# A change to a kernel

A Trainium2 kernel in Tile for eight cores. Each change is traced through the code before it is run; then its result is given, and at the end why.

## The inputs

From the reference program:

~~~python
D_MODEL = 2048
BATCH = 1
SEQ = 512
DEPTH = 1
DIFF_HEADS = 8
DIFF_D = 64
NSA_HEADS = 8
NSA_KV = 2
NSA_GROUP = NSA_HEADS // NSA_KV
NSA_DK = 128
NSA_DV = 128
CMP_LEN = 32
CMP_STRIDE = 16
CMP_HIDDEN = 256
SLC_LEN = 64
SLC_TOPK = 16
WINDOW = 512
N_BUCKETS = 32
MAX_DISTANCE = 128
D_FF = 5632
CONV_W = 3
Q_BLOCK = 128
EPS = 1e-6
NEG = -1e30
FORCE = 1e30
TINY = 1e-30
DIFF_QK = DIFF_HEADS * 2 * DIFF_D
DIFF_V = DIFF_HEADS * 2 * DIFF_D
NSA_Q = NSA_HEADS * NSA_DK
NSA_K = NSA_KV * NSA_DK
NSA_V = NSA_KV * NSA_DV
N_GATES = NSA_HEADS * 3
SPLIT_SIZES = (DIFF_QK, DIFF_QK, DIFF_V, NSA_Q, NSA_K, NSA_V, NSA_K, NSA_V, NSA_K, NSA_V, N_GATES)
IN_COLS = 2 * DIFF_QK + DIFF_V + NSA_Q + 3 * (NSA_K + NSA_V) + N_GATES
MIX_WIDTH = DIFF_HEADS * 2 * DIFF_D + NSA_HEADS * NSA_DV
kernel_name = 'hybrid_diffattn_nsa_convglu_block'
_drawn_inputs = setup_float32
def setup_float32(seed: int = 0) -> dict:
    key = jax.random.key(0)
    ks = jax.random.split(key, 24)
    f32 = jnp.float32
    def nrm(k, shape, scale):
        return jax.random.normal(k, shape, f32) * scale
    def gain(k, shape):
        return 1.0 + 0.05 * jax.random.normal(k, shape, f32)
    return {
        'x': nrm(ks[0], (BATCH, SEQ, D_MODEL), 1.0),
        'pre_mix_norm': gain(ks[1], (DEPTH, D_MODEL)),
        'w_in': nrm(ks[2], (DEPTH, D_MODEL, IN_COLS), D_MODEL ** -0.5),
        'lambda_q1': nrm(ks[3], (DEPTH, DIFF_D), 0.1),
        'lambda_k1': nrm(ks[4], (DEPTH, DIFF_D), 0.1),
        'lambda_q2': nrm(ks[5], (DEPTH, DIFF_D), 0.1),
        'lambda_k2': nrm(ks[6], (DEPTH, DIFF_D), 0.1),
        'diff_subln': gain(ks[7], (DEPTH, 2 * DIFF_D)),
        'cmp_pos_k': nrm(ks[8], (DEPTH, CMP_LEN, NSA_DK), 0.1),
        'cmp_pos_v': nrm(ks[9], (DEPTH, CMP_LEN, NSA_DV), 0.1),
        'cmp_k_w1': nrm(ks[10], (DEPTH, CMP_LEN * NSA_DK, CMP_HIDDEN), (CMP_LEN * NSA_DK) ** -0.5),
        'cmp_k_w2': nrm(ks[11], (DEPTH, CMP_HIDDEN, NSA_DK), CMP_HIDDEN ** -0.5),
        'cmp_v_w1': nrm(ks[12], (DEPTH, CMP_LEN * NSA_DV, CMP_HIDDEN), (CMP_LEN * NSA_DV) ** -0.5),
        'cmp_v_w2': nrm(ks[13], (DEPTH, CMP_HIDDEN, NSA_DV), CMP_HIDDEN ** -0.5),
        'rel_bias': nrm(ks[14], (N_BUCKETS, DIFF_HEADS + NSA_HEADS), 0.5),
        'w_out': nrm(ks[15], (DEPTH, MIX_WIDTH, D_MODEL), MIX_WIDTH ** -0.5),
        'post_mix_norm': gain(ks[16], (DEPTH, D_MODEL)),
        'pre_ffn_norm': gain(ks[17], (DEPTH, D_MODEL)),
        'w_up': nrm(ks[18], (DEPTH, D_MODEL, 2 * D_FF), D_MODEL ** -0.5),
        'conv_w': nrm(ks[19], (DEPTH, CONV_W, 2 * D_FF), CONV_W ** -0.5),
        'conv_b': nrm(ks[20], (DEPTH, 2 * D_FF), 0.01),
        'w_down': nrm(ks[21], (DEPTH, D_FF, D_MODEL), D_FF ** -0.5),
        'post_ffn_norm': gain(ks[22], (DEPTH, D_MODEL)),
    }
def setup_float32(seed=0):
    import zlib
    import numpy as np
    out = dict(_drawn_inputs(seed))
    spreads = {}
    factors = {'lambda_q2': 8.0, 'cmp_pos_k': 8.0, 'conv_b': 6.92}
    for name, (base, spread) in spreads.items():
        noise = np.random.default_rng([zlib.crc32(name.encode()), seed]).standard_normal(out[name].shape)
        drawn = base * np.exp(spread * noise) if base else spread * noise
        out[name] = __import__('jax').numpy.asarray(drawn.astype(out[name].dtype))
    for name, factor in factors.items():
        out[name] = (out[name] * factor).astype(out[name].dtype)
    return out
def setup_inputs():
    return {k: jnp.asarray(v).astype(jnp.bfloat16) for k, v in setup_float32(0).items()}
~~~

## The kernel

This version passes the check below. Parts that the changes do not touch are left out, as marked.

~~~python
import math
import numpy as np
import ml_dtypes
import concourse.bass as bass
from concourse import mybir
BF = mybir.dt.bfloat16
F32 = mybir.dt.float32
AF = mybir.ActivationFunctionType
OP = mybir.AluOpType
AX = mybir.AxisListType
GROUPS = [list(range(8))]
ALL = ("core_a", "core_b", "hbm")
# ... lines 13 to 18 stand in the diff
class _Sched:
    HOP = 0.12
    def __init__(self, cap):
        self.cap, self.ops = cap, []
    def op(self, eng, dur, fn, r=(), w=(), h=(), rank=0, lat=0.0):
        engs = eng if isinstance(eng, tuple) else (eng,)
        durs = dur if isinstance(dur, tuple) else (dur,) * len(engs)
        self.ops.append(dict(engs=engs, durs=durs, fn=fn, r=r, w=w, h=h, rank=rank, lat=lat, seq=len(self.ops)))
    def order(self, sources, hold):
# ... lines 28 to 45 left out
        while todo:
# ... lines 47 to 52 left out
            while started:
                started = False
                for o in sorted(todo, key=lambda o: (o["rank"], o["seq"])):
                    pe = o["engs"][0] == "P"
                    if any(avail.get(k, 1e9) - (self.HOP if pe and k in writer and writer[k]["engs"][0] == "P" else 0.0) > now + 1e-9 for k in o["need"]):
# ... lines 58 to 74 left out
                    o["start"], o["eng"] = now, o["engs"][i]
# ... lines 76 to 112 left out
def kernel(tc, ins, outs):
# ... lines 114 to 124 left out
    def ag(dst, src, pattern, stream):
        with tc.collective(replica_groups=GROUPS, shared_outs=[dst], sems=1, stream=stream) as cc:
            (recv,) = cc.sems
            inc = cc.remote_dma_broadcast_einops(dst, src, remote_sem=recv, repeat=pattern)
# ... lines 129 to 132 left out
    with es:
# ... lines 134 to 141 left out
        pid = nc.sync.partition_id()
# ... lines 143 to 151 left out
        onesf = per.tile([128, 128], F32, name="onesf")
        mhalf = per.tile([128, 4], F32, name="mhalf")
        wout = per.tile([128, 16, 256], BF, name="wout")
        wu = per.tile([128, 16, 1408], BF, name="wu")
        xres = per.tile([128, 4, 256], BF, name="xres")
# ... lines 157 to 173 left out
        ssx = per.tile([128, 4], F32, name="ssx")
        rs = per.tile([128, 4], F32, name="rs")
# ... lines 176 to 187 left out
        B = {"x2": p2a.tile([128, 4, 256], F32, name="x2"),
             "mixA": [p2a.tile([128, 8, 2, 128], BF, name="mixA%d" % t) for t in range(4)],
             "stA": [p2a.tile([128, 8, 4], F32, name="stA%d" % t) for t in range(4)]}
        p1b = pb_.enter_context(tc.sbuf_pool(name="p1b", bufs=1, side="right"))
        E = mybir.EngineType
        with tc.manual_schedule(engines={E.PE, E.DVE, E.Activation, E.SP}):
# ... lines 194 to 223 left out
            def load_w(dst, c0, n, k0, k1, src0):
                nc.sync.dma_start(
                    out=dst[:, k0:k1, c0:c0 + n],
                    in_=w_in[0, k0 * 128:k1 * 128, bass.ds(src0, n)].rearrange("(k p) c -> p k c", p=128))
            cmp_col = 4096 + (r4 // 2) * 256 + grp * 128
            swa_col = 4608 + r4 * 256 + grp * 128
            for k0, k1 in ((0, 2), (2, 4), (4, 8), (8, 12), (12, 16)):
                load_w(wA, 0, 128, k0, k1, cmp_col)
                load_w(wA, 128, 128, k0, k1, swa_col)
        def w1_load(nm):
            for h in range(4):
                nc.sync.dma_start(out=w1[:, h * 4:h * 4 + 4, :], in_=ins[nm][0, h * 512:h * 512 + 512, :].rearrange("(l p) h -> p l h", p=128))
        with tc.If((pid // 2) % 2 == 0) as cmp_:
# ... lines 237 to 239 left out
        with tc.manual_schedule(engines={E.PE, E.DVE, E.Activation, E.SP}):
            gpid = nc.gpsimd.partition_id()
            nc.vector.memset(tabs[32:33, :], NEG)
            nc.gpsimd.dma_start(out=tabs[0:32, 0:1], in_=ins["rel_bias"][:, bass.ds(gpid, 1)])
            nc.gpsimd.dma_start(out=tabs[0:32, 1:2], in_=ins["rel_bias"][:, bass.ds(gpid + 8, 1)])
            nc.gpsimd.dma_start(out=onehot[:], in_=onehot_d[:, :])
            nc.gpsimd.dma_start(out=identf[:], in_=identf_d[:, :])
            nc.gpsimd.dma_start(out=prow[0:32, :], in_=ins["cmp_pos_k"][0])
            nc.gpsimd.dma_start(out=prow[32:64, :], in_=ins["cmp_pos_v"][0])
            nc.gpsimd.dma_start(out=flip[:], in_=flip_d[:, :])
            for i, nm in enumerate(("lambda_q1", "lambda_k1", "lambda_q2", "lambda_k2")):
                nc.gpsimd.dma_start(out=lamv[:, i, :], in_=ins[nm][0:1, :].broadcast_to([128, 64]))
            for (dst, src) in ((crow[:, 0:3, :], ins["conv_w"][0]), (crow[:, 3:4, :], ins["conv_b"])):
                s3 = src.rearrange("j (a c) -> j a c", a=2)
                for a in range(2):
                    nc.gpsimd.dma_start(out=dst[a * 5:a * 5 + 5], in_=s3[:, a, bass.ds(gpid * 704, 640)].rearrange("j (i p) -> i j p", p=128))
                nc.gpsimd.dma_start(out=dst[10:11].rearrange("i j (a p) -> i j a p", a=2), in_=s3[:, :, bass.ds(gpid * 704 + 640, 64)].rearrange("j a (i p) -> i j a p", p=64))
            nc.vector.memset(onesf[:], 1.0)
            nc.vector.memset(mhalf[:], -0.5)
# ... lines 259 to 262 left out
            nc.vector.tensor_scalar(out=gcol[:, 17:18], in0=gcol[:, 16:17], scalar1=1.0 - LAM_INIT, scalar2=None, op0=OP.mult)
            for t in range(4):
                for kb in range(4):
# ... lines 266 to 269 left out
                    if kb % 2 == 0 or (t % 2 == 1 and kb == 1):
                        nc.vector.tensor_tensor(
                            out=xT[:, kb * 4:kb * 4 + 4, t * 128:(t + 1) * 128], in0=tp[:],
                            in1=gcol[:, kb * 4:kb * 4 + 4].unsqueeze(2).broadcast_to([128, 4, 128]), op=OP.mult)
                    else:
                        for j in range(4):
                            k = kb * 4 + j
                            nc.scalar.activation(xT[:, k, t * 128:(t + 1) * 128], tp[:, j, :], AF.Copy, scale=gcol[:, k:k + 1])
            acc = [bank_a([128, 512]) for _ in range(2)]
            marks = []
            def pass1(k0, k1):
                for k in range(k0, k1):
                    for c in range(2):
                        mm_ = nc.tensor.matmul(acc[c][:], wA[:, k, c * 128:(c + 1) * 128], xT[:, k, :], start=k == 0, stop=k == 15)
                    marks.append(mm_)
            pass1(0, 4)
            nc.scalar.activation(scr[:], xr[0][:], AF.Square, accum_out=ssx[:, 0:1])
# ... lines 287 to 294 stand in the diff
            for h0, hn in ((0, 512), (512, 128)):
                tp = bank_b([2, 512])
                nc.tensor.matmul(tp[:, 0:hn], tabs[:], onehot[:, h0:h0 + hn], start=True, stop=True)
                nc.vector.tensor_copy(rrow[:, h0:h0 + hn], tp[:, 0:hn])
            pass1(4, 12)
            n0 = len(nc.cur_bb.bb.instructions)
            for k0 in range(0, 16, 2):
                load_w(wA2, 0, 128, k0, k0 + 2, pid * 128)
                load_w(wA2, 128, 128, k0, k0 + 2, 1024 + pid * 128)
                if k0 == 6:
                    nc.sync.dma_start(out=rdram[:], in_=rrow[:])
            for i in list(nc.cur_bb.bb.instructions[n0:]):
                if "DMA" in type(i).__name__.upper():
                    tc.add_manual_dep(i, marks[8].ins.name, mybir.DependencyInfo(mybir.DependencyClass.Sync, mybir.DependencyReason.DATA), reason="paced loads")
                    break
            for k0 in range(0, 16, 2):
                load_w(wB, 0, 128, k0, k0 + 2, 3072 + pid * 128)
                if k0 == 2:
                    for h in range(2):
                        src = rdram[h:h + 1, :]
                        hk = bass.AP(src.tensor, src.offset, [[1, 128], [1, 512]])
                        nc.sync.dma_start(out=hank[h][:], in_=hk)
            nc.sync.dma_start(out=cmask[:], in_=cmask_d[:, :, :])
            nc.sync.dma_start(out=w2[:, 0, :, :], in_=ins["cmp_k_w2"][0].rearrange("(h p) c -> p h c", p=128))
            nc.sync.dma_start(out=w2[:, 1, :, :], in_=ins["cmp_v_w2"][0].rearrange("(h p) c -> p h c", p=128))
            for k0 in range(0, 16, 2):
                load_w(wB, 128, 128, k0, k0 + 2, 2048 + pid * 128)
                if k0 % 8 == 0:
                    load_w(wB, 256, 3, k0, k0 + 8, 5632 + pid * 3)
# ... lines 324 to 327 left out
            nc.vector.tensor_copy(pos_sel[:], posT[:].rearrange("p a b l -> p (a b) l")[:, bass.ds(vpid % 4, 1), :].rearrange("p a l -> p (a l)"))
            pass1(12, 14)
            rp = bank_b([128, 512])
            for t in range(4):
                nc.tensor.matmul(rp[:, t * 128:(t + 1) * 128], onesf[:], dgf[:, t, :], start=True, stop=True)
# ... lines 333 to 337 left out
        at = es.enter_context(tc.sbuf_pool(name="at", bufs=2, reuse_waits="tile"))
        hpre = at.tile([128, 2, 62], F32, name="hpre", bufs=1)
        hsq = at.tile([128, 2, 62], F32, name="hsq", bufs=1)
        lc = at.tile([128, 4, 31], F32, name="lc", bufs=1)
        cneg = at.tile([128, 4, 31], F32, name="cneg", bufs=1)
        pc = at.tile([128, 4, 32], BF, name="pc", bufs=1)
        cst = at.tile([128, 3, 4], F32, name="cst", bufs=1)
        def kv(i, c0, n):
            return kvx[:].rearrange("p (g i) f -> p g i f", g=2)[:, bass.ds(tgrp, 1), i, c0:c0 + n].rearrange("p g f -> p (g f)")
        vgrp = vpid // 4
        E = mybir.EngineType
        V, S, T, G = nc.vector, nc.scalar, nc.tensor, nc.gpsimd
        cap = {"a": 4, "b": 4, "pt": 4, "mix": 4, "ods": 2, "dgo": 2, "cv": 4, "yg": 2, "h2": 2, "h2l": 2, "fo": 2, "act": 2, "actA": 2, "fin": 2}
# ... lines 351 to 359 left out
        def actt(n, acc=False):
            return 0.06 + 0.00083 * n + (0.095 if acc else 0.0)
# ... lines 362 to 369 left out
        def ev_kv():
            V.tensor_tensor(out=exch[:], in0=acc[1][:], in1=rsb[:], op=OP.mult)
        def ev_dq(u):
            c = slice(u * 256, u * 256 + 256)
            V.scalar_tensor_tensor(out=dqT[:, c], in0=acc[2][:, c], scalar=0.125, in1=rsb[:, c], op0=OP.mult, op1=OP.mult)
        def ev_dk(u):
            c = slice(u * 256, u * 256 + 256)
            V.tensor_tensor(out=dkT[:, c], in0=acc[3][:, c], in1=rsb[:, c], op=OP.mult)
        def ev_nq(u):
            c = slice(u * 256, u * 256 + 256)
            V.scalar_tensor_tensor(out=nqT[:, c], in0=st_["nqp"][:, c], scalar=128.0 ** -0.5, in1=rsb[:, c], op0=OP.mult, op1=OP.mult)
# ... lines 381 to 383 left out
        op("G", 0.1, lambda: ag(kvx[:, :, 0:256], exch[:, 0:256], "R p f -> S p R f", "kv"), r=("exch",), w=(("kvx", 0),), rank=-8, lat=5.5)
        def kv_second():
            trig = ag(kvx[:, :, 256:512], exch[:, 256:512], "R p f -> S p R f", "kv2")
            tc.add_manual_dep(trig.ins, st_["nq_last"].ins.name, mybir.DependencyInfo(mybir.DependencyClass.Sync, mybir.DependencyReason.DATA), reason="after the loads")
            return trig
        op("G", 0.1, kv_second, r=("exch", ("nq", 0, 12)), w=(("kvx", 1),), rank=-3, lat=5.5)
        def nq(u, k0, k1):
            if u == 0 and k0 == 0:
                st_["nqp"] = bank_a([128, 512])
            c = slice(u * 256, u * 256 + 256)
            for k in range(k0, k1):
# ... lines 395 to 397 left out
        def qk(u, k0, k1):
            if u == 0 and k0 == 0:
                acc.extend([bank_a([128, 512]), bank_a([128, 512])])
            cc = slice(u * 256, u * 256 + 256)
            for k in range(k0, k1):
# ... lines 403 to 405 left out
        for u in range(2):
            rk = -5 if u == 0 else 60
            for k0 in range(0, 16, 4):
                op("P", 1.06, lambda u=u, k0=k0: qk(u, k0, k0 + 4), r=("p1", ("wA2", k0)) + prev, w=(("qk", u, k0),),
                   h=(("a", "acc2"), ("a", "acc3")), rank=rk)
                prev = (("qk", u, k0),)
            op("D", 0.35, lambda u=u: ev_dq(u), r=(("qk", u, 12),), w=(("dqT", u),), h=(("a", "acc2"),), rank=rk - 2)
            op("D", 0.35, lambda u=u: ev_dk(u), r=(("qk", u, 12),), w=(("dkT", u),), h=(("a", "acc3"),), rank=rk - 2)
        prev = ()
        for u in range(2):
            rk = -4 if u == 0 else 61
            for k0 in range(0, 16, 4):
                op("P", 0.53, lambda u=u, k0=k0: nq(u, k0, k0 + 4), r=(("wBq", k0),) + prev, w=(("nq", u, k0),), h=(("a", "nqp"),), rank=rk)
                prev = (("nq", u, k0),)
# ... lines 420 to 423 left out
            h = i // 2
            for l in range((i % 2) * 8, (i % 2) * 8 + 8):
                T.matmul(st_["hp"][:, h, 0:31], w1[:, l, h * 128:(h + 1) * 128],
                         blk[:, :, l], start=l == 0, stop=l == 15)
        for i in range(4):
            op("P", 0.62, lambda i=i: compress(i), r=("blk",) + ((("cmp", i - 1),) if i else ()), w=(("cmp", i),), h=(("b", "hp"),), rank=-6)
        op("D", 0.13, lambda: cx_copy(),
# ... lines 431 to 444 stand in the diff
                nc.sync.dma_start(out=wout[:, k0:k0 + 2, :], in_=ins["w_out"][0, k0 * 128:(k0 + 2) * 128, :].rearrange("(k p) c -> p k c", p=128))
            nc.sync.dma_start(out=xres[:], in_=x[0, :, bass.ds(pid * 256, 256)].rearrange("(t p) c -> p t c", p=128))
# ... lines 447 to 458 stand in the diff
            st_["bt", h] = bank_b([128, 512])
            T.matmul(st_["bt", h][:], flip[:], hank[h][:], start=True, stop=True)
        for h in range(2):
            op("P", 0.27, lambda h=h: bias(h), r=("hank",), w=(("btp", h),), h=(("b", "bt", h),), rank=-10)
            op("S", 0.48, lambda h=h: S.copy(bt[h][:], st_["bt", h][:]), r=(("btp", h),), w=(("bt", h),), h=(("b", "bt", h),), rank=-10)
        def lam():
            V.tensor_tensor(out=lamp[:], in0=lamv[:, 0:4:2, :], in1=lamv[:, 1:4:2, :], op=OP.mult)
            V.tensor_reduce(out=lams[:], in_=lamp[:], axis=AX.X, op=OP.add)
        def lam2():
            V.tensor_scalar(out=lams[:, 0:1], in0=lams[:, 0:1], scalar1=LAM_INIT, scalar2=None, op0=OP.add)
# ... lines 469 to 478 left out
        op("P", 0.15, conv_consts, r=("p1",), w=("cvp",), h=(("b", "cvp"),), rank=140)
        op("D", 0.12, lambda: V.tensor_copy(convc[:, :, 0:11], st_["cvp"][:, :, 0:11]), r=("cvp",), w=("convc",), h=(("b", "cvp"),), rank=140)
        op("G", 0.6, lambda: G.tensor_scalar(out=cneg[:], in0=cmask[:], scalar1=1.0, scalar2=-NEG, op0=OP.subtract, op1=OP.mult), r=("cmask",), w=("cneg",), rank=-5)
# ... lines 482 to 485 left out
        def gate_fin(t):
            V.tensor_scalar(out=gates[:, t, :], in0=gates[:, t, :], scalar1=0.5, scalar2=0.5, op0=OP.mult, op1=OP.add)
            V.tensor_copy(coef[:, t, 2:4], gates[:, t, 1:3])
        for t in range(4):
            rk = (-3, 62, 63, 64)[t]
            op("P", 1.1, lambda t=t: dv_mm(t), r=("wBdv",), w=(("dvp", t),), h=(("b", "dv", t),), rank=rk)
            op("S", 0.25, lambda t=t: S.activation(dv[:, t, :], st_["dv", t][:, 0:128], AF.Copy, scale=rs[:, t:t + 1]), r=(("dvp", t),), w=(("dv", t),), h=(("b", "dv", t),), rank=rk)
            op("S", 0.15, lambda t=t: S.activation(gates[:, t, :], st_["dv", t][:, 128:131], AF.Tanh, scale=rsh[:, t:t + 1]), r=(("dvp", t),), w=(("gt", t),), h=(("b", "dv", t),), rank=rk)
            op("D", 0.2, lambda t=t: gate_fin(t), r=(("gt", t),), w=(("gate", t),), rank=rk)
        def open_p2():
            pb_.close()
            B["p2"] = p2 = es.enter_context(tc.sbuf_pool(name="p2", bufs=1, side="right", reuse_waits="tile"))
            B["wd"] = wd = p2.tile([128, 8, 5, 256], BF, name="wd")
            B["wdr"] = wdr = p2.tile([128, 4, 256], BF, name="wdr")
            B["h2T"] = p2.tile([128, 16, 514], BF, name="h2T")
            wdn = ins["w_down"][0]
# ... lines 502 to 504 left out
            for par, rows in ((0, slice(64, 128)), (1, slice(0, 64))):
                nc.sync.dma_start(out=wdr[rows, :, :], in_=wdn.rearrange("(r e q) c -> q r e c", q=704, e=2)[640:704, :, par])
            G.memset(B["h2T"][:, :, 0:2], 0.0)
        op("SP", 0.01, open_p2, r=tuple(("dvp", t) for t in range(4)) + ("cxx", ("kvx", 0), ("kvx", 1), ("nqT", 0), ("nqT", 1), ("qk", 1, 12), ("bt", 0), ("bt", 1), ("coef", 0), "convc"), w=("P2",), rank=-20)
# ... lines 509 to 512 left out
        for u in range(2):
            rk = 20 if u == 0 else 190
            for j, dst in ((0, vs), (1, vw)):
                op("P", pe(256), lambda j=j, u=u: kv_tr(j, u), r=(("kvx", u),), w=(("kvp", j, u),), h=(("b", "kv", j, u),), rank=rk)
                op(("S", "D"), (0.27, 0.34), {"S": lambda j=j, u=u, dst=dst: S.copy(dst[:, 2 * u:2 * u + 2, :], st_["kv", j, u][:]),
                                             "D": lambda j=j, u=u, dst=dst: V.tensor_copy(dst[:, 2 * u:2 * u + 2, :], st_["kv", j, u][:])},
# ... lines 519 to 564 left out
        op("D", 0.1, lambda: V.tensor_copy(kcT[:], st_["kc"][:, 0:31]), r=("kcp",), w=("kcT",), h=(("b", "kc"),), rank=-2)
        op("P", 0.25, vc_mm, r=("hid",), w=("vcp",), h=(("b", "vc"),), rank=-1)
        op(("S", "D"), (0.17, 0.2), {"S": lambda: S.copy(vc[:], st_["vc"][:]), "D": lambda: V.tensor_copy(vc[:], st_["vc"][:])},
           r=("vcp",), w=("vc",), h=(("b", "vc"),), rank=0)
# ... lines 569 to 581 left out
               {"D": lambda t0=t0, t1=t1: V.tensor_copy(pcT[0:31, t0:t1], st_["pc", t0][0:31, t0:t1]),
                "S": lambda t0=t0, t1=t1: S.copy(pcT[0:31, t0:t1], st_["pc", t0][0:31, t0:t1])},
               r=(("pcp", t0),), w=tuple(("pcT", t) for t in range(t0, t1)), h=(("b", "pc", t0),), rank=-2 if t0 == 0 else 90)
        exps = ["lam2"] + [("c3", t) for t in range(4)]
        def attention(t):
# ... lines 587 to 589 left out
            for h in range(2):
                rk = t * 100 + 30 * h
                def scores(h, i):
                    if i == 0:
                        A["lsum", h] = at.tile([128, 2], F32, name="lsum%d" % h, bufs=3)
                        A["nmx", h] = at.tile([128, 2], F32, name="nmx%d" % h, bufs=3)
                        A["cc", h] = at.tile([128, 2], F32, name="cc%d" % h, bufs=3)
                    A["s", h, i] = sp = bank_a([128, 512])
                    if h == 0:
                        rows = slice(i * 64, i * 64 + 64)
                        T.matmul(sp[:, 0:nk], dqT[rows, qs], dkT[rows, 0:nk], start=True, stop=True)
                    else:
                        T.matmul(sp[:, 0:nk], nqT[:, qs], kv(2 * i, 0, nk), start=True, stop=True)
                def smax(h, i):
                    sp = A["s", h, i]
                    V.tensor_tensor_reduce(out=sp[:, 0:nk], in0=sp[:, 0:nk], in1=bt[h][:, 384 - t * 128:512],
                                           scale=-1.0, scalar=3.0e38, op0=OP.add, op1=OP.min, accum_out=A["nmx", h][:, i:i + 1])
                def sexp(h, i):
                    m = 2 * h + i
                    A["p", m] = p = at.tile([128, 512], BF, name="p%d" % m, bufs=2)
                    S.activation(p[:, 0:nk], A["s", h, i][:, 0:nk], AF.Exp, bias=A["nmx", h][:, i:i + 1], scale=-1.0,
                                 accum_out=A["lsum", h][:, i:i + 1])
                def sdiag(h, i, e):
                    m = 2 * h + i
                    A["dg", m] = d = at.tile([128, 128], BF, name="dg%d" % m, bufs=2)
                    if e == "S":
                        S.activation(d[:], ident[:], AF.Copy, scale=A["cc", h][:, i:i + 1])
                    else:
                        V.tensor_scalar(out=d[:], in0=ident[:], scalar1=A["cc", h][:, i:i + 1], scalar2=None, op0=OP.mult)
                for i in range(2):
                    m = 2 * h + i
                    ha, hp_ = ("a", "s", t, m), ("p%d" % m, t)
                    src = (("dqT", t // 2), ("dkT", t // 2), ("dkT", 0)) if h == 0 else (("nqT", t // 2),) + tuple(("kvx", u) for u in range(t // 2 + 1))
                    pre = (("s", t, h, 0),) if i else ()
                    op("P", pe(nk) * (0.6 if h == 0 else 1), lambda h=h, i=i: scores(h, i), r=src + pre, w=(("s", t, h, i),), h=(ha,), rank=rk)
                    op("D", dvp(nk), lambda h=h, i=i: smax(h, i), r=(("s", t, h, i), ("bt", h)), w=(("mx", t, m),), h=(ha,), rank=rk + 1)
                    op("S", actt(nk, True), lambda h=h, i=i: sexp(h, i), r=(("mx", t, m),), w=(("x", t, m),), h=(ha, hp_), rank=rk + 2)
                    exps.append(("x", t, m))
                xs = (("x", t, 2 * h), ("x", t, 2 * h + 1))
                op("D", 0.08, lambda h=h: V.tensor_scalar(out=A["cc", h][:], in0=A["lsum", h][:], scalar1=TINY, scalar2=None, op0=OP.max), r=xs, w=(("k1", t, h),), rank=rk + 3)
                op("D", 0.09, lambda h=h: V.reciprocal(out=A["cc", h][:], in_=A["cc", h][:]), r=(("k1", t, h),), w=(("k2", t, h),), rank=rk + 3)
                op("D", 0.08, lambda h=h: V.tensor_tensor(out=A["cc", h][:], in0=A["cc", h][:], in1=coef[:, t, 2 * h:2 * h + 2], op=OP.mult),
# ... lines 632 to 636 left out
            def tr(key, ms):
                A["pp", key] = pp = bank_b([128, 4, 128])
                A["pt", key] = at.tile([128, 4, 128], BF, name="pt", bufs=4)
# ... lines 640 to 642 left out
            def tr_ev(key, e):
                o, i_ = A["pt", key][:, 0:t + 1, :], A["pp", key][:, 0:t + 1, :]
                S.copy(o, i_) if e == "S" else V.tensor_copy(o, i_)
            for key, ms, rk in (("d", (0, 1), t * 100 + 10), ("s", (2,), t * 100 + 40), ("w", (3,), t * 100 + 41)):
                hh = (("b", "pp", t, key), ("pt", t, key))
                op("P", pe(nk * len(ms)), lambda key=key, ms=ms: tr(key, ms), r=tuple(("x", t, m) for m in ms) + tuple(("dg", t, m) for m in ms),
                   w=(("pp", t, key),), h=hh + tuple(("p%d" % m, t) for m in ms) + tuple(("dg%d" % m, t) for m in ms), rank=rk)
                op(("S", "D"), (actt(nk), dvp(nk)), {e: (lambda key=key, e=e: tr_ev(key, e)) for e in "SD"}, r=(("pp", t, key),), w=(("pt", t, key),), h=hh, rank=rk)
            def pv_d():
                A["od"] = bank_b([128, 128])
                for kb in range(t + 1):
                    T.matmul(A["od"][:], A["pt", "d"][:, kb, :], dv[:, kb, :], start=kb == 0, stop=kb == t)
# ... lines 655 to 664 stand in the diff
                    S.activation(A["dgo"][:], ident[:], AF.Copy, scale=A["sso"][:, 1:2])
                else:
                    V.tensor_scalar(out=A["dgo"][:], in0=ident[:], scalar1=A["sso"][:, 1:2], scalar2=None, op0=OP.mult)
            def od_t():
                A["odt"] = bank_b([128, 128])
                T.matmul(A["odt"][:], A["ods"][:], A["dgo"][:], start=True, stop=True)
            def get_mix():
                if "mix" not in A:
                    A["mix"] = at.tile([128, 2, 128], BF, name="mix", bufs=4)
                return A["mix"]
# ... lines 675 to 685 stand in the diff
            def pv_n():
                A["on"] = on = bank_b([128, 128])
                T.matmul(on[:], vc[:], pcT[0:31, t, :], start=True, stop=False)
                for kb in range(t + 1):
                    T.matmul(on[:], vs[:, kb, :], A["pt", "s"][:, kb, :], start=False, stop=False)
                for kb in range(t + 1):
                    T.matmul(on[:], vw[:, kb, :], A["pt", "w"][:, kb, :], start=False, stop=kb == t)
            hn = ("b", "on", t)
            op("P", pe(2 * nk + 128), pv_n, r=(("pt", t, "s"), ("pt", t, "w"), *((("v", j, u) for j in range(2) for u in range(t // 2 + 1))), "vc", ("pcT", t)), w=(("on", t),),
               h=(hn, ("pt", t, "s"), ("pt", t, "w")), rank=rk)
            op(("S", "D"), (actt(128), 0.2), {"S": lambda: S.copy(get_mix()[:, 1, :], A["on"][:]), "D": lambda: V.tensor_copy(get_mix()[:, 1, :], A["on"][:])},
               r=(("on", t),), w=(("m1", t),), h=(hn, ("mix", t)), rank=rk)
            op("G", 0.15, lambda: ag(B["mixA"][t][:], A["mix"][:], "R p j f -> S p R j f", "mix%d" % (t % 2)), r=(("m0", t), ("m1", t)), w=(("mixA", t),),
               h=(("mix", t),), rank=rk, lat=4.2)
            def out_mm(j):
                if j == 0:
                    A["y"] = bank_b([128, 256])
                for R in range(8):
                    T.matmul(A["y"][:], B["mixA"][t][:, R, j, :], wout[:, j * 8 + R, :], start=j == 0 and R == 0, stop=j == 1 and R == 7)
            def y_sq():
# ... lines 706 to 726 stand in the diff
            op("D", 0.36, y_x, r=(("yg", t), ("q0", t)), w=(("q1", t),), h=(("yg", t),), rank=rk)
            op("G", 0.15, lambda: ag(B["stA"][t][:], A["st"][:], "R p f -> S p R f", "st%d" % (t % 2)), r=(("q0", t), ("q1", t), ("q2", t)), w=(("stA", t),), rank=rk, lat=3.8)
# ... lines 729 to 743 stand in the diff
                A["h2"] = at.tile([128, 256], BF, name="h2")
                V.scalar_tensor_tensor(out=A["h2"][:], in0=B["x2"][:, t, :], scalar=A["r12"][:, 1:2], in1=g2b[:], op0=OP.mult, op1=OP.mult)
            def n10():
                A["h2p"] = bank_b([128, 2, 128], BF)
                for j in range(2):
                    T.transpose(A["h2p"][:, j, :], A["h2"][:, j * 128:(j + 1) * 128], ident[:])
            def n11():
                A["h2l"] = at.tile([128, 2, 128], BF, name="h2l")
# ... lines 752 to 764 stand in the diff
            op("G", 0.15, lambda: ag(B["h2T"][:, :, 2 + t * 128:2 + (t + 1) * 128], A["h2l"][:], "R p j f -> S p (R j) f", "h%d" % (t % 2)),
               r=(("h2l", t), "P2"), w=(("h2T", t),), h=(("h2l", t),), rank=rk, lat=4.0)
        for t in range(4):
            attention(t)
        def ffn(t):
            A = {}
            rhs = slice(t * 128, t * 128 + 130)
# ... lines 772 to 778 left out
            def mm(idx):
                A["u", idx] = u = bank_a([128, 130])
                h2T = B["h2T"]
                for k in range(16):
                    if idx < 10:
                        c0 = idx * 128 if idx < 5 else 704 + (idx - 5) * 128
                        T.matmul(u[:], wu[:, k, c0:c0 + 128], h2T[:, k, rhs], start=k == 0, stop=k == 15)
                    else:
                        T.matmul(u[0:64, :], wu[:, k, 640:704], h2T[:, k, rhs], start=k == 0, stop=k == 15)
                        T.matmul(u[64:128, :], wu[:, k, 1344:1408], h2T[:, k, rhs], start=k == 0, stop=k == 15)
            def e1(idx):
                A["cv", idx] = cv = at.tile([128, 128], F32, name="cv", bufs=4)
                S.activation(cv[:], A["u", idx][:, 2:130], AF.Identity, bias=convc[:, 3, idx:idx + 1], scale=convc[:, 2, idx:idx + 1])
            def e2(idx):
                cv = A["cv", idx]
                V.scalar_tensor_tensor(out=cv[:], in0=A["u", idx][:, 1:129], scalar=convc[:, 1, idx:idx + 1], in1=cv[:], op0=OP.mult, op1=OP.add)
            def e3(idx):
                b, j = where[idx]
                if b not in A:
                    A[b] = at.tile([128, 512], BF, name=b, tag=tags[b])
                V.scalar_tensor_tensor(out=A[b][:, j * 128:(j + 1) * 128], in0=A["u", idx][:, 0:128], scalar=convc[:, 0, idx:idx + 1], in1=A["cv", idx][:], op0=OP.mult, op1=OP.add)
            rk = 1000 + t * 100
            prev = ()
            for n, idx in enumerate((0, 5, 1, 6, 2, 7, 3, 8, 4, 9, 10)):
                hu, hc, hb = ("a", "u", t, idx), ("cv", t, idx), (tags[where[idx][0]], "u", t)
                op("P", 1.08, lambda idx=idx: mm(idx), r=dep + ("convc",) + prev, w=(("u", t, idx),), h=(hu,), rank=rk)
# ... lines 805 to 808 left out
            def get_act():
                if "act" not in A:
                    A["act"] = at.tile([128, 6, 128], BF, name="act", bufs=2)
                    G.memset(A["act"][0:64, 5, :], 0.0)
# ... lines 813 to 815 left out
            def mu(o, a, b):
                V.tensor_tensor(out=o(), in0=a(), in1=b(), op=OP.mult)
# ... lines 818 to 827 left out
            def send_act():
                A["actA"] = B["p2"].tile([128, 8, 6, 128], BF, name="actA", tag="actA", bufs=2)
                return ag(A["actA"][:], A["act"][:], "R p i f -> S p R i f", "act%d" % (t % 2))
            op("G", 0.15, send_act, r=(("a0", t), ("a1", t), ("a2", t)), w=(("actA", t),), h=(ha, ("actA", t)), rank=rk, lat=7.0)
            def pair(e):
                v = A["actA"][:].rearrange("p (r e) i f -> p r e i f", e=2)
                o, i_ = v[0:64, :, 0, 5, :], v[64:128, :, 1, 5, :]
                S.copy(o, i_) if e == "S" else V.tensor_copy(o, i_)
            op(("D", "S"), (0.35, 0.48), {e: (lambda e=e: pair(e)) for e in "SD"}, r=(("actA", t),), w=(("pair", t),), h=(("actA", t),), rank=rk - 300)
            def down(j):
# ... lines 838 to 840 left out
                for R in (2 * j, 2 * j + 1):
                    for i in range(5):
                        T.matmul(y[:], actA[:, R, i, :], B["wd"][:, R, i, :], start=j == 0 and R == 0 and i == 0, stop=False)
                if j == 3:
                    for R in range(4):
                        T.matmul(y[:], actA[:, 2 * R, 5, :], B["wdr"][:, R, :], start=False, stop=R == 3)
            rk = 1000 + (t + 2) * 100 + 50
            hy = ("b", "z", t)
            prev = ()
            for j in range(4):
                op("P", 1.32 if j < 3 else 1.84, lambda j=j: down(j), r=(("actA", t),) + prev + ((("pair", t),) if j == 3 else ()), w=(("z", t, j),), h=(hy, ("actA", t)), rank=rk)
                prev = (("z", t, j),)
            def d1():
# ... lines 854 to 860 stand in the diff
            def d3():
                A["stB"] = B["p2"].tile([128, 8, 4], F32, name="stB", tag="stB", bufs=2)
# ... lines 863 to 873 stand in the diff
            def d8():
                A["fin"] = B["p2"].tile([128, 8, 256], BF, name="fin", tag="fin", bufs=2)
                return ag(A["fin"][:], A["fo"][:], "R p f -> S p R f", "fin%d" % (t % 2))
            def d9():
                nc.sync.dma_start(out=out[0, t * 128:(t + 1) * 128, :], in_=A["fin"][:].rearrange("p r f -> p (r f)"))
            rk -= 160
            op("S", 0.37, d1, r=(("z", t, 3),), w=(("d1", t),), h=(hy,), rank=rk)
# ... lines 881 to 888 stand in the diff
        for t in range(4):
            ffn(t)
# ... lines 891 to 905 stand in the diff
~~~

## The check

Each version is built for the chip and then run in the instruction-level simulator with its race detector on. The run must end, and the outputs must be finite and agree with the reference within bounds. A version can fail by a data race, a semaphore race, a deadlock, NaN or inf, wrong values, a read of memory that it has not written, or a refusal by the build. The simulator fills memory that was never written with NaN and refuses most reads of bytes that still belong to an earlier tile. Tile gives a tile its slot at its first write; tiles of one tag take their slots in the order in which the code first writes them, while other ready work may be reordered; a deadlock over slots is found when the kernel is built. The race detector takes semaphore waits and drains, with what follows from them, as order. Queue order serves between TensorE's matmuls and transposes, except in the row-tile case below; on another engine it does not order a compute instruction's write after an earlier compute instruction's read, whatever the distance. It also counts as data races, when nothing orders them, two engines on one PSUM bank and 32-partition quadrant, reads included; two matmuls from different row tiles of one tiling mode into one bank and quadrant; and two Pool instructions in which different Q7 cores both read or both write the same 16 partitions, the cores being counted from each operand's start partition. A wait on an engine's compute instruction covers its earlier compute instructions. Most reads of SBUF or PSUM bytes last written under another tensor's name are refused, padding included.

## Change 1, to the kernel above

~~~diff
--- before.py
+++ after.py
@@ -13,6 +13,7 @@
 D = 2048
 EPS = 1e-6
 TINY = 1e-30
+RD = 1.0 / math.sqrt(2048.0)
 GC = math.sqrt(2.0 / math.pi)
 NEG = -1e30
 LAM_INIT = 0.8 - 0.6 * math.exp(-0.0)
@@ -287,8 +288,8 @@
             nc.scalar.activation(scr[:], xr[1][:], AF.Square, accum_out=ssx[:, 1:2])
             for t in (2, 3):
                 nc.vector.tensor_tensor_reduce(out=scr2[:], in0=xr[t][:], in1=xr[t][:], scale=1.0, scalar=0.0, op0=OP.mult, op1=OP.add, accum_out=ssx[:, t:t + 1])
-            nc.vector.tensor_scalar(out=rs[:], in0=ssx[:], scalar1=1.0 / D, scalar2=EPS, op0=OP.mult, op1=OP.add)
-            nc.gpsimd.tensor_tensor(out=rs[:], in0=rs[:], in1=mhalf[:], op=OP.pow)
+            nc.vector.tensor_scalar(out=ssx[:], in0=ssx[:], scalar1=1.0 / D, scalar2=EPS, op0=OP.mult, op1=OP.add)
+            nc.gpsimd.tensor_tensor(out=rs[:], in0=ssx[:], in1=mhalf[:], op=OP.pow)
             nc.vector.tensor_scalar(out=rsh[:], in0=rs[:], scalar1=0.5, scalar2=None, op0=OP.mult)
             for t in range(4):
                 nc.vector.tensor_scalar(out=dgf[:, t, :], in0=identf[:], scalar1=rs[:, t:t + 1], scalar2=None, op0=OP.mult)
@@ -431,14 +432,15 @@
            r=(("cmp", 3),), w=("cxo",), h=(("b", "hp"),), rank=-6)
         def cx_copy():
             st_["cxo"] = V.tensor_copy(cxo[:, 0:62].rearrange("p (h c) -> p h c", h=2), st_["hp"][:, :, 0:31])
-        def wu_load(k0, k1):
-            wup = ins["w_up"][0].rearrange("k (a c) -> k a c", a=2)
-            for k in range(k0, k1):
-                rows = slice(k * 128, (k + 1) * 128)
+        def wu_load():
+            wup = ins["w_up"][0].rearrange("(k p) (a c) -> p k a c", p=128, a=2)
+            wuv = wu[:].rearrange("p k (a c) -> p k a c", a=2)
+            for c0 in (0, 256):
                 for a in range(2):
-                    nc.sync.dma_start(out=wu[:, k, a * 704:a * 704 + 448], in_=wup[rows, a, bass.ds(pid * 704, 448)])
-                nc.sync.dma_start(out=wu[:, k, :].rearrange("p (a c) -> p a c", a=2)[:, :, 448:704],
-                                  in_=wup[rows, :, bass.ds(pid * 704 + 448, 256)])
+                    for k in range(0, 16, 2):
+                        nc.sync.dma_start(out=wuv[:, k:k + 2, a, c0:c0 + 256], in_=wup[:, k:k + 2, a, bass.ds(pid * 704 + c0, 256)])
+            for k in range(16):
+                nc.sync.dma_start(out=wuv[:, k, :, 512:704], in_=wup[:, k, :, bass.ds(pid * 704 + 512, 192)])
         def late_loads():
             n0 = len(nc.cur_bb.bb.instructions)
             for k0 in range(0, 16, 2):
@@ -447,12 +449,11 @@
             nc.sync.dma_start(out=g1b[:], in_=ins["post_mix_norm"][0:1, :].broadcast_to([128, 256]))
             nc.sync.dma_start(out=g2b[:], in_=ins["pre_ffn_norm"][0:1, :].broadcast_to([128, 256]))
             nc.sync.dma_start(out=g3b[:], in_=ins["post_ffn_norm"][0:1, :].broadcast_to([128, 256]))
-            wu_load(0, 13)
             for i in list(nc.cur_bb.bb.instructions[n0:]):
                 if "DMA" in type(i).__name__.upper():
                     tc.add_manual_dep(i, st_["cxo"].ins.name, mybir.DependencyInfo(mybir.DependencyClass.Sync, mybir.DependencyReason.DATA), reason="after the exchange starts")
                     break
-        op("SP", 0.01, lambda: wu_load(13, 16), r=("late", ("qk", 1, 12)), w=("late2",), rank=-6)
+        op("SP", 0.01, wu_load, r=("late", ("qk", 1, 12)), w=("late2",), rank=-6)
         op("SP", 0.01, late_loads, r=("cxo",), w=("late",), rank=-6)
         op("G", 0.1, lambda: ag(cxx[:], cxo[:], "R p f -> S p R f", "cx"), r=("cxo",), w=("cxx",), rank=-6, lat=5.5)
         def bias(h):
@@ -655,10 +656,10 @@
             def od_sq():
                 A["sso"] = at.tile([128, 2], F32, name="sso", bufs=3)
                 osq = at.tile([128, 128], BF, name="osq", bufs=1)
-                S.activation(osq[:], A["od"][:], AF.Square, accum_out=A["sso"][:, 0:1])
-            def od_cp():
+                V.tensor_tensor_reduce(out=osq[:], in0=A["od"][:], in1=A["od"][:], scale=1.0 / 128, scalar=EPS, op0=OP.mult, op1=OP.add, accum_out=A["sso"][:, 0:1])
+            def od_cp(e):
                 A["ods"] = at.tile([128, 128], BF, name="ods")
-                V.tensor_copy(A["ods"][:], A["od"][:])
+                S.copy(A["ods"][:], A["od"][:]) if e == "S" else V.tensor_copy(A["ods"][:], A["od"][:])
             def od_g(e):
                 A["dgo"] = at.tile([128, 128], BF, name="dgo")
                 if e == "S":
@@ -675,11 +676,9 @@
             rk = t * 100 + 50
             ho = ("b", "od", t)
             op("P", pe(nk), pv_d, r=(("pt", t, "d"),) + tuple(("dv", j) for j in range(t + 1)), w=(("od", t),), h=(ho, ("pt", t, "d")), rank=rk)
-            op("S", actt(128, True), od_sq, r=(("od", t),), w=(("sq", t),), h=(ho,), rank=rk)
-            op("D", 0.2, od_cp, r=(("od", t),), w=(("ods", t),), h=(ho, ("ods", t)), rank=rk + 1)
-            op("D", 0.08, lambda: V.tensor_scalar(out=A["sso"][:, 1:2], in0=A["sso"][:, 0:1], scalar1=1.0 / 128, scalar2=EPS, op0=OP.mult, op1=OP.add),
-               r=(("sq", t),), w=(("r1", t),), rank=rk)
-            op("G", 0.55, lambda: G.tensor_tensor(out=A["sso"][:, 1:2], in0=A["sso"][:, 1:2], in1=mhalf[:, 0:1], op=OP.pow), r=(("r1", t),), w=(("r2", t),), rank=rk)
+            op("D", 0.25, od_sq, r=(("od", t),), w=(("sq", t),), h=(ho,), rank=rk)
+            op(("S", "D"), (0.17, 0.2), {"S": lambda: od_cp("S"), "D": lambda: od_cp("D")}, r=(("od", t),), w=(("ods", t),), h=(ho, ("ods", t)), rank=rk + 1)
+            op("G", 0.55, lambda: G.tensor_tensor(out=A["sso"][:, 1:2], in0=A["sso"][:, 0:1], in1=mhalf[:, 0:1], op=OP.pow), r=(("sq", t),), w=(("r2", t),), rank=rk)
             op(("D", "S"), (0.17, 0.3), {e: (lambda e=e: od_g(e)) for e in "SD"}, r=(("r2", t),), w=(("dgo", t),), h=(("dgo", t),), rank=rk)
             op("P", 0.1, od_t, r=(("dgo", t), ("ods", t)), w=(("odt", t),), h=(("b", "odt", t), ("ods", t), ("dgo", t)), rank=rk)
             op("S", 0.25, lambda: S.activation(get_mix()[:, 0, :], A["odt"][:], AF.Copy, scale=gcol[:, 17:18]), r=(("odt", t),), w=(("m0", t),), h=(("b", "odt", t), ("mix", t)), rank=rk)
@@ -706,21 +705,21 @@
                 A["st"] = at.tile([128, 4], F32, name="st", bufs=3)
                 G.memset(A["st"][:, 3:4], 0.0)
                 sc = at.tile([128, 256], BF, name="sc")
-                S.activation(sc[:], A["y"][:], AF.Square, accum_out=A["st"][:, 0:1])
+                S.activation(sc[:], A["y"][:], AF.Square, scale=RD, accum_out=A["st"][:, 0:1])
             def y_g():
                 A["yg"] = at.tile([128, 256], F32, name="yg")
                 V.tensor_tensor(out=A["yg"][:], in0=A["y"][:], in1=g1b[:], op=OP.mult)
             def y_x():
                 sc2 = at.tile([128, 256], BF, name="sc2", tag="sc")
-                V.tensor_tensor_reduce(out=sc2[:], in0=xres[:, t, :], in1=A["yg"][:], scale=2.0, scalar=0.0,
+                V.tensor_tensor_reduce(out=sc2[:], in0=xres[:, t, :], in1=A["yg"][:], scale=2.0 / D, scalar=0.0,
                                        op0=OP.mult, op1=OP.add, accum_out=A["st"][:, 1:2])
             def y_gsq():
                 sc = at.tile([128, 256], BF, name="sc")
-                S.activation(sc[:], A["yg"][:], AF.Square, accum_out=A["st"][:, 2:3])
+                S.activation(sc[:], A["yg"][:], AF.Square, scale=RD, accum_out=A["st"][:, 2:3])
             rk = t * 100 + 20
             hy = ("b", "y", t)
             for j in range(2):
-                op("P", 1.06, lambda j=j: out_mm(j), r=(("mixA", t),) + ((("y", t, 0),) if j else ()), w=(("y", t, j),), h=(hy,), rank=rk)
+                op("P", 1.5 if t < 2 else 1.06, lambda j=j: out_mm(j), r=(("mixA", t),) + ((("y", t, 0),) if j else ()), w=(("y", t, j),), h=(hy,), rank=rk)
             op("D", 0.36, y_g, r=(("y", t, 1),), w=(("yg", t),), h=(hy, ("yg", t)), rank=rk)
             op("S", 0.37, y_sq, r=(("y", t, 1),), w=(("q0", t),), h=(hy,), rank=rk)
             op("S", 0.4, y_gsq, r=(("yg", t), ("q0", t)), w=(("q2", t),), h=(("yg", t),), rank=rk)
@@ -729,15 +728,19 @@
             def n1():
                 A["tot"] = at.tile([128, 4], F32, name="tot", bufs=3)
                 A["r12"] = at.tile([128, 2], F32, name="r12", bufs=3)
-                V.tensor_reduce(out=A["tot"][:], in_=B["stA"][t][:].rearrange("p r f -> p f r"), axis=AX.X, op=OP.add)
-            def pre(c, src):
-                V.tensor_scalar(out=A["r12"][:, c:c + 1], in0=A["tot"][:, src:src + 1], scalar1=1.0 / D, scalar2=EPS, op0=OP.mult, op1=OP.add)
-            def pw(c):
-                return G.tensor_tensor(out=A["r12"][:, c:c + 1], in0=A["r12"][:, c:c + 1], in1=mhalf[:, 0:1], op=OP.pow)
-            def n4():
-                V.scalar_tensor_tensor(out=A["tot"][:, 3:4], in0=A["tot"][:, 2:3], scalar=A["r12"][:, 0:1], in1=A["tot"][:, 1:2], op0=OP.mult, op1=OP.add)
+                sr = at.tile([128, 8], F32, name="sr")
+                V.tensor_tensor_reduce(out=sr[:], in0=B["stA"][t][:, :, 0], in1=onesf[:, 0:8], scale=1.0, scalar=EPS, op0=OP.mult, op1=OP.add, accum_out=A["tot"][:, 0:1])
+            def na():
+                return G.tensor_tensor(out=A["r12"][:, 0:1], in0=A["tot"][:, 0:1], in1=mhalf[:, 0:1], op=OP.pow)
+            def nb():
+                A["bs"] = at.tile([128, 2], F32, name="bs", bufs=3)
+                V.tensor_reduce(out=A["tot"][:, 1:3], in_=B["stA"][t][:, :, 1:3].rearrange("p r f -> p f r"), axis=AX.X, op=OP.add)
+                V.reciprocal(out=A["bs"][:, 0:1], in_=A["tot"][:, 0:1])
+                V.scalar_tensor_tensor(out=A["bs"][:, 1:2], in0=A["tot"][:, 2:3], scalar=A["bs"][:, 0:1], in1=ssx[:, t:t + 1], op0=OP.mult, op1=OP.add)
             def n5():
-                V.scalar_tensor_tensor(out=A["tot"][:, 3:4], in0=A["tot"][:, 3:4], scalar=A["r12"][:, 0:1], in1=ssx[:, t:t + 1], op0=OP.mult, op1=OP.add)
+                return G.tensor_scalar(out=A["r12"][:, 1:2], in0=A["r12"][:, 0:1], scalar1=A["tot"][:, 1:2], scalar2=A["bs"][:, 1:2], op0=OP.mult, op1=OP.add)
+            def nc_():
+                return G.tensor_tensor(out=A["r12"][:, 1:2], in0=A["r12"][:, 1:2], in1=mhalf[:, 0:1], op=OP.pow)
             def n8():
                 V.scalar_tensor_tensor(out=B["x2"][:, t, :], in0=A["yg"][:], scalar=A["r12"][:, 0:1], in1=xres[:, t, :], op0=OP.mult, op1=OP.add)
             def n9():
@@ -752,13 +755,11 @@
                 V.tensor_copy(A["h2l"][:], A["h2p"][:])
             rk = t * 100 + 15
             op("D", 0.1, n1, r=(("stA", t),), w=(("n1", t),), rank=rk)
-            op("D", 0.08, lambda: pre(0, 0), r=(("n1", t),), w=(("n2", t),), rank=rk)
-            op("G", 0.55, lambda: pw(0), r=(("n2", t),), w=(("n3", t),), rank=rk)
-            op("D", 0.13, n4, r=(("n3", t),), w=(("n4", t),), rank=rk)
+            op("G", 0.55, na, r=(("n1", t),), w=(("n3", t),), rank=rk)
+            op("D", 0.45, nb, r=(("n1", t),), w=(("n4", t),), rank=rk)
             op("D", 0.4, n8, r=(("n3", t),), w=(("x2", t),), h=(("yg", t),), rank=rk + 1)
-            op("D", 0.13, n5, r=(("n4", t),), w=(("n5", t),), rank=rk)
-            op("D", 0.08, lambda: pre(1, 3), r=(("n5", t),), w=(("n6", t),), rank=rk)
-            op("G", 0.55, lambda: pw(1), r=(("n6", t),), w=(("n7", t),), rank=rk)
+            op("G", 0.1, n5, r=(("n4", t), ("n3", t)), w=(("n5", t),), rank=rk)
+            op("G", 0.55, nc_, r=(("n5", t),), w=(("n7", t),), rank=rk)
             op("D", 0.4, n9, r=(("x2", t), ("n7", t)), w=(("h2", t),), h=(("h2", t),), rank=rk)
             op("P", 0.16, n10, r=(("h2", t),), w=(("h2p", t),), h=(("b", "h2p", t), ("h2", t)), rank=rk)
             op("D", 0.2, n11, r=(("h2p", t),), w=(("h2l", t),), h=(("b", "h2p", t), ("h2l", t)), rank=rk)
@@ -854,7 +855,7 @@
                 A["st"] = at.tile([128, 4], F32, name="st3")
                 G.memset(A["st"][:, 1:4], 0.0)
                 sc = at.tile([128, 256], BF, name="sc")
-                S.activation(sc[:], A["y"][:], AF.Square, accum_out=A["st"][:, 0:1])
+                S.activation(sc[:], A["y"][:], AF.Square, scale=RD, accum_out=A["st"][:, 0:1])
             def d2():
                 A["yg"] = at.tile([128, 256], F32, name="yg3", tag="yg")
                 V.tensor_tensor(out=A["yg"][:], in0=A["y"][:], in1=g3b[:], op=OP.mult)
@@ -863,11 +864,10 @@
                 return ag(A["stB"][:], A["st"][:], "R p f -> S p R f", "st%d" % (t % 2))
             def d4():
                 A["tot"] = at.tile([128, 2], F32, name="tot3")
-                V.tensor_reduce(out=A["tot"][:, 0:1], in_=A["stB"][:, :, 0], axis=AX.X, op=OP.add)
-            def d5():
-                V.tensor_scalar(out=A["tot"][:, 1:2], in0=A["tot"][:, 0:1], scalar1=1.0 / D, scalar2=EPS, op0=OP.mult, op1=OP.add)
+                sr = at.tile([128, 8], F32, name="sr")
+                V.tensor_tensor_reduce(out=sr[:], in0=A["stB"][:, :, 0], in1=onesf[:, 0:8], scale=1.0, scalar=EPS, op0=OP.mult, op1=OP.add, accum_out=A["tot"][:, 0:1])
             def d6():
-                return G.tensor_tensor(out=A["tot"][:, 1:2], in0=A["tot"][:, 1:2], in1=mhalf[:, 0:1], op=OP.pow)
+                return G.tensor_tensor(out=A["tot"][:, 1:2], in0=A["tot"][:, 0:1], in1=mhalf[:, 0:1], op=OP.pow)
             def d7():
                 A["fo"] = at.tile([128, 256], BF, name="fo")
                 V.scalar_tensor_tensor(out=A["fo"][:], in0=A["yg"][:], scalar=A["tot"][:, 1:2], in1=B["x2"][:, t, :], op0=OP.mult, op1=OP.add)
@@ -881,8 +881,7 @@
             op("D", 0.36, d2, r=(("z", t, 3),), w=(("d2", t),), h=(hy, ("yg", "z", t)), rank=rk)
             op("G", 0.15, d3, r=(("d1", t),), w=(("d3", t),), rank=rk, lat=3.8)
             op("D", 0.1, d4, r=(("d3", t),), w=(("d4", t),), rank=rk)
-            op("D", 0.08, d5, r=(("d4", t),), w=(("d5", t),), rank=rk)
-            op("G", 0.55, d6, r=(("d5", t),), w=(("d6", t),), rank=rk)
+            op("G", 0.55, d6, r=(("d4", t),), w=(("d6", t),), rank=rk)
             op("D", 0.4, d7, r=(("d6", t), ("d2", t), ("x2", t)), w=(("d7", t),), h=(("yg", "z", t), ("fo", t)), rank=rk)
             op("G", 0.15, d8, r=(("d7", t),), w=(("d8", t),), h=(("fo", t), ("fin", t)), rank=rk, lat=4.2)
             op("SP", 0.1, d9, r=(("d8", t),), w=(("d9", t),), h=(("fin", t),), rank=rk, lat=3.0)
@@ -891,15 +890,7 @@
         plan = sch.order({"p1": 0.0, ("wA2", 0): 0.0, ("wA2", 4): 1.0, ("wA2", 8): 3.3, ("wA2", 12): 6.0, "hank": 9.5, ("wBq", 0): 8.0, ("wBq", 4): 9.2,
                           ("wBq", 8): 10.2, ("wBq", 12): 11.0, "cmask": 12.0, "wBdv": 16.0}, [("a", "acc%d" % i) for i in range(2)])
         with tc.manual_schedule(engines={E.PE, E.Activation, E.DVE, E.SP}):
-            last = None
             for o in plan:
                 fn = o["fn"]
                 fn = fn[o["eng"]] if isinstance(fn, dict) else fn
-                if o["eng"] == "G":
-                    if last is None:
-                        last = fn()
-                    else:
-                        with tc.issue_after(last.ins):
-                            last = fn()
-                else:
-                    fn()
+                fn()
~~~

### Trace

1. The hunks in order.
 - `RD`: new constant, 1/sqrt(2048).
 - `ssx` takes the mean plus EPS in place, and Pool's pow reads `ssx` into `rs`.
 - `wu_load`: three column bands, all issued from one SP op (`late2`).
 - `late_loads` loses `wu_load(0, 13)`.
 - `od_sq` moves from ScalarE to a VectorE `tensor_tensor_reduce` with `A["od"]` as both inputs. `od_cp` may run on S or D. The `r1` op goes, and pow reads `sso[:,0:1]`.
 - `y_sq`, `y_gsq` and `y_x` are scaled by 1/D.
 - The norm chain is rewritten: `n1`, `na`, `nb`, `n5`, `nc_`, with new tags `sr` and `bs`.
 - `d1` is scaled, `d4` adds EPS through its reduce, and `d5` goes.
 - The final loop drops `tc.issue_after` between G ops.

2. `ssx`. Does the in-place value still serve its later reader? Before, `ssx` held the raw sum and `n5` added it before `pre(1, 3)` divided by D and added EPS. Now `nc.vector.tensor_scalar(out=ssx[:], in0=ssx[:], scalar1=1.0 / D, scalar2=EPS` stores mean + EPS once. `nb` adds `ssx[:, t:t + 1]` and nothing divides afterwards. The pow reads `ssx` and writes `rs`, and Tile tracks that edge. Readers in lines left out are not visible.

3. Norm algebra. With s0 = sum y²/D, s1 = 2·sum(x·yg)/D and s2 = sum yg²/D, `n1` gives tot0 = sum over 8 cores of s0, starting at EPS. The reading of `scalar` as the reduce's start agrees with `smax`, where `scalar=3.0e38` starts a min.
 `na` gives r = tot0^-0.5. `nb` gives bs1 = s2/tot0 + ssx, and 1/tot0 = r². `n5` gives r·s1 + bs1, which is mean(x2²) + EPS. `nc_` takes the power -0.5. The old chain computed r(r·s2 + s1) + ssx, which is the same after scaling. Square applies its scale first, so RD yields y²/D. The values match.

4. Operands of the chain. `B["stA"][t][:, :, 0]` is [128, 8] in SBUF, and `onesf[:, 0:8]` is SBUF, set by `nc.vector.memset(onesf[:], 1.0)`. `tot[:, 1:3]` is written by the reduce in `nb` before `reciprocal` and the fused op. `n5` on Pool takes two fp32 [128,1] scalars, all in SBUF.
 `r12[:, 0:1]` is written by `na`, and `n5` lists `("n3", t)`. Tile supplies the semaphore between the Pool ops. `n8` reads column 0 while Pool writes column 1, so the bytes are disjoint. `tot` column 3 is never written, but nothing printed reads it now.

5. Tags `sr` and `bs`. `sr` has two slots and is a write-only scratch; `n1` and `d4` are both on VectorE. `bs` has three slots, like `tot` and `r12`. Growth is small: sr 2×32 bytes and bs 3×8 bytes per partition before padding. The total cannot be formed, as the pools are left out. No slot waits on a later-issued reader in the printed lines.

6. `wu_load`. Are all 1408 columns covered? Bands are 0..256, 256..512 and 512..704, for a = 0 and 1. First trip: c0=0, a=0, k=0, destination `wuv[:, 0:2, 0, 0:256]`, shape [128, 2, 256], and the source has the same shape. A middle trip: c0=256, a=0, k=8, columns 256..512. Last paired trip: c0=256, a=1, k=14, rows 1792..2047. The tail is 192 wide for 16 values of k, shape [128, 2, 192]. 512+192 = 704, so the cover is exact.
 Destination partitions come from dim 0. The `late` anchor still finds a DMA after `n0`: the wout loads come after it. The FFN matmuls that read `wu` are traced later, and Tile gives them the wait.

7. Loss of `issue_after`. The block added only NoSync ordering edges among Pool instructions; it held no semaphore. Data edges through tiles remain, and `kv_second` keeps its manual dep. Pool is absent from `manual_schedule(engines={E.PE, E.Activation, E.DVE, E.SP})`, so Pool work may be reordered. Every core builds the same order, so no printed line has one core's collective order differ from another's. The collective machinery itself is left out, so the risk here stays modest.

8. `od_sq`. The line is `V.tensor_tensor_reduce(out=osq[:], in0=A["od"][:], in1=A["od"][:], ...)`. Where is `A["od"]`? `pv_d` sets `A["od"] = bank_b([128, 128])`, and `T.matmul(A["od"][:], ...)` writes it. TensorE writes only PSUM, so both tensor inputs are in PSUM.
 The Trainium skill, under PSUM, states that a VectorE instruction may take at most one tensor input from PSUM, and that a second is read as zeros with no error from the chip. The exception is pointer scalars and two match pairs; this instruction is neither. That both inputs are the same tile does not change it.
 The neighbouring uses differ. `smax` pairs PSUM `sp` with `bt`, which `S.copy` fills. `y_g` pairs `y` with SBUF `g1b`. The scr2 reduce reads two `xr` tiles; their allocation is left out. No other printed instruction takes two PSUM tensors. The old code avoided it with a one-input ScalarE Square.

9. Consequence of step 8. All four t run it, on every schedule, since `od_sq` is D only. If the second input reads as zero, each product is 0 and the accumulator is EPS = 1e-6. `dgo` is then 1e-6^-0.5 = 1000 times identity, where the right factor is 1/rms of `od`. The differential half of `mix` would be wrong by a large factor. The value is finite, so it would show as wrong values. If the builder checks the operand rule, the kernel is refused before any run. Which of the two holds is not shown in printed lines.

10. PSUM sharing of `od`. `od_sq` on D and `od_cp` on S or D read one bank. Tile serializes two engines on one bank within a tensor, so no collision follows. `osq` has one slot and one writing engine.

11. `d4` and `d6`. `stB[:, :, 0]` times ones, with EPS as start, gives mean + EPS. `d6` reads column 0 and writes column 1, and `d7` reads column 1. Dependencies run d3, d4, d6, d7, so dropping `d5` leaves no dangling key.

12. Weighing. The arithmetic, the loads and the renamed keys hold. The one firm fault is the pair of PSUM inputs in `od_sq`, met on every schedule. An illegal operand is met first at the build, so a refusal is the leading forecast. Wrong values come next, if the build lets it through and the simulator models the zeros. A pass remains possible only if neither enforces the rule. Pool reordering in step 7 ranks below.

Verdict before the run: the build refuses it (chance of passing: 30 in 100).

### Result

The version was refused by the build.

~~~text
AssertionError: custom_op TENSOR_TENSOR_REDUCE: in0 and in1 are both PSUM; copy one to SBUF first
~~~

## Trying a fix

Step 8 found this fault: `in0 and in1 are both PSUM` fits `od_sq`, whose two inputs are `A["od"]` from `bank_b`. One input must be an SBUF copy, and `A["ods"]` from `od_cp` already is one, so `od_sq` has to follow `("ods", t)`. No other printed reduce pairs two PSUM tiles.

~~~diff
--- before.py
+++ after.py
@@ -657,5 +657,5 @@
                 A["sso"] = at.tile([128, 2], F32, name="sso", bufs=3)
                 osq = at.tile([128, 128], BF, name="osq", bufs=1)
-                V.tensor_tensor_reduce(out=osq[:], in0=A["od"][:], in1=A["od"][:], scale=1.0 / 128, scalar=EPS, op0=OP.mult, op1=OP.add, accum_out=A["sso"][:, 0:1])
+                V.tensor_tensor_reduce(out=osq[:], in0=A["od"][:], in1=A["ods"][:], scale=1.0 / 128, scalar=EPS, op0=OP.mult, op1=OP.add, accum_out=A["sso"][:, 0:1])
             def od_cp(e):
                 A["ods"] = at.tile([128, 128], BF, name="ods")
@@ -677,5 +677,5 @@
             ho = ("b", "od", t)
             op("P", pe(nk), pv_d, r=(("pt", t, "d"),) + tuple(("dv", j) for j in range(t + 1)), w=(("od", t),), h=(ho, ("pt", t, "d")), rank=rk)
-            op("D", 0.25, od_sq, r=(("od", t),), w=(("sq", t),), h=(ho,), rank=rk)
+            op("D", 0.25, od_sq, r=(("od", t), ("ods", t)), w=(("sq", t),), h=(ho, ("ods", t)), rank=rk)
             op(("S", "D"), (0.17, 0.2), {"S": lambda: od_cp("S"), "D": lambda: od_cp("D")}, r=(("od", t),), w=(("ods", t),), h=(ho, ("ods", t)), rank=rk + 1)
             op("G", 0.55, lambda: G.tensor_tensor(out=A["sso"][:, 1:2], in0=A["sso"][:, 0:1], in1=mhalf[:, 0:1], op=OP.pow), r=(("sq", t),), w=(("r2", t),), rank=rk)
~~~

`od_sq` now reads one PSUM tile and one SBUF tile, and the key `("ods", t)` places it after the copy that writes the latter. The square becomes `od` times its bf16 rounding, a small relative error. `od_t` already outlives `od_sq`, so the `ods` slot is held no longer. The refusal hid everything later: the left-out pool totals, the reordered Pool work after `issue_after` went, and the new `sr` and `bs` slots. These leave some doubt. Chance of passing: 77 in 100.

The patched version passed the check.

The patched version passed, which confirms that one SBUF input satisfies the build and that the hidden parts of change 1 hold in the check; it was not run on a chip. The patch cures the fault. It fixes the order of the two readers of the `od` bank, which Tile already kept from overlapping: `od_sq` now waits for `od_cp`. It also squares with one bf16-rounded factor. No other printed place shows the slip.

## Why change 1 failed

The deciding rule is on the Trainium skill's PSUM page: a VectorE instruction may take at most one tensor input from PSUM, and naming one tile twice makes two inputs. Before the change, the square was a ScalarE activation with a single tensor input, so the forbidden pair did not arise.

On a chip. The build refuses this version, so no program exists and nothing reaches a chip.

The trace in hindsight. The forecast was right. Step 8 decided it, and its count of PSUM inputs holds. Step 9 left open whether the builder enforces the rule; the message settles that it does, so its zero-product arithmetic, giving EPS and a factor of 1000, was not run. Step 12 kept a 30 percent chance on that same doubt.

The doubts of steps 2, 5 and 7 (the in-place `ssx`, the new tags, the loss of `issue_after`) rested partly on left-out lines. The patched version keeps all three and passed the check. Step 8's sentence that no other printed instruction takes two PSUM tensors rests in part on allocations not printed, such as that of `rsb`.

To carry over. When a VectorE instruction takes two tensor inputs, as when a ScalarE Square of a matmul result is moved there, check where each input lives. At most one may be in PSUM, and the same PSUM tile given as both `in0` and `in1` is two PSUM inputs; here the build refused it.
